# Two-layer adaptive-norm mixer transformer with dense and top-two routed expert FFNs

A Trainium2 kernel in raw Bass, and a series of changes to it. Each change is traced through the code, then its result is given.

The kernel runs two layers over three tiles of 128 tokens: adaptive norm, an attention, gated-channel and convolution mixer, then a dense feed-forward in layer 0 and eight routed experts in layer 1. The sync queue streams weight chunks into `raw`, the scalar engine rounds them into `whi`, the vector engine puts the remainder into `wlo`, and the tensor engine multiplies with both parts. Each expert gathers its rows through `perm`, runs `gate_up` and `project`, and scatters `yhi` and `ylo` back through `permT` into PSUM, from where the vector engine adds them into `f`. Many SBUF buffers are views at fixed offsets of one arena, so different names share bytes at different times. Counting semaphores such as `s_lo`, `s_pe`, `s_scm` and `s_acc` order the engines.

## The inputs

The reference program's inputs, by name, type and shape:

~~~text
x_prompt: float32 [1, 128, 1024]
x_sample: float32 [1, 256, 1024]
cache_k: float32 [1, 2, 128, 8, 64]
cache_v: float32 [1, 2, 128, 8, 64]
c: float32 [1, 1024]
c_ctx: float32 [1024]
w_ada: float32 [2, 1024, 6144]
b_ada: float32 [2, 6144]
norm_g: float32 [2, 4, 1024]
w_in: float32 [2, 1024, 2816]
w_out: float32 [2, 1024, 1024]
rpb: float32 [2, 8, 15, 31]
g_v: float32 [2, 256]
w_s: float32 [2, 4, 128, 128]
b_s: float32 [2, 4, 128]
w_conv: float32 [2, 256, 3]
w_ffn_gu: float32 [1, 1024, 5632]
w_ffn_d: float32 [1, 2816, 1024]
w_router: float32 [1, 1024, 8]
w_moe_gu: float32 [1, 8, 1024, 5632]
w_moe_d: float32 [1, 8, 2816, 1024]
~~~

## The kernel

This version passes the check below. Parts that the changes do not touch are left out, as marked.

~~~python
from contextlib import ExitStack
import concourse.bass as bass
from concourse import mybir
F32 = mybir.dt.float32
F32R = mybir.dt.float32r
I32 = mybir.dt.int32
U32 = mybir.dt.uint32
ALU = mybir.AluOpType
ACT = mybir.ActivationFunctionType
AX_X = mybir.AxisListType.X
P = 128
NT = 3
D = 1024
KT = D // P
DEPTH = 2
HD = 64
NH = 8
D_ATT, D_CM, D_CV = 512, 256, 256
D_IN = 3 * D_ATT + 2 * D_CM + 3 * D_CV
OQ, OK, OV = 0, D_ATT, 2 * D_ATT
OU = 3 * D_ATT
OVM = OU + D_CM
OB = OVM + D_CM
OC = OB + D_CV
OH = OC + D_CV
D_FF = 2816
FK = D_FF // P
NE = 8
N_MOD = 6
EPS = 1e-6
NEG = -1e30
GW = 64
KH, KW = 8, 16
NDR = 6
ROWS = 4
SCALE = HD ** -0.5
CHUNK = 2048
RAW = 3
SPL = 3
ADA_B = N_MOD * D // 512
WIN_B = 6
N_ADA, N_WIN, N_WOUT = 2 * ADA_B, 11, 4
GU_B = D_FF // 256
N_GU, N_WD = 2 * GU_B, FK // 2
N_FFN = N_GU + N_WD
ADA_SEQ = [0, 1, 2, 3, 4, 5, 10, 11, 6, 7, 8, 9]
HEAD = 4
ADA_IN_WIN = {w: HEAD + w - 1 for w in range(1, 1 + ADA_B - HEAD)}
ADA_IN_WD = {2 * i + 1: i for i in range(HEAD)}
# ... lines 50 to 63 left out
STREAM = stream()
PLACE = {c: n for n, c in enumerate(STREAM)}
EXP0 = len(STREAM)
assert EXP0 % RAW == 0 and N_FFN % RAW == 0
def turned(i):
    return sum(b // 2 not in (2, 5) for b in ADA_SEQ[:i + 1])
def mix_col(kt):
    return [OQ, OQ + 128, OQ + 256, OQ + 384, OU, OU + 128, OB, OB + 128][kt]
def build(nc, x_prompt, x_sample, cache_k, cache_v, c, c_ctx, w_ada, b_ada, norm_g, w_in, w_out, rpb,
          g_v, w_s, b_s, w_conv, w_ffn_gu, w_ffn_d, w_router, w_moe_gu, w_moe_d,
          y_prompt, y_sample, new_k, new_v, x_park, rpb_pad):
    with ExitStack() as ctx:
        ctx.enter_context(nc.allow_non_contiguous_dma(reason="a few small vectors go to columns"))
        def sb(name, shape, dt=F32):
            return ctx.enter_context(nc.sbuf_tensor(name, shape, dt))
        def sem(name):
            return ctx.enter_context(nc.semaphore(name))
# ... lines 81 to 107 left out
        def at(name, off, shape, dt=F32):
            n = 4
            for s in shape[1:]:
                n *= s
            end[0] = max(end[0], arena + off + n)
            assert arena + off + n <= nc.sbuf_usable_end, (name, arena + off + n, nc.sbuf_usable_end)
            return nc.alloc_sbuf_tensor_at(name, shape, dt, offset=arena + off)
        hf = at("hf", 0, [P, KT, NT * P])
        pr = at("pr", 0, [P, NT, D_IN])
        qT = at("qT", 33792, [P, 4, NT * P])
# ... lines 118 to 131 left out
        gate_m = at("gate_m", 74784, [P, D])
        shift = at("shift", 78912, [P, 4, P])
        win_mask = at("win_mask", 80960, [P, GW])
        hhi = at("hhi", 0, [P, FK, NT * P], F32R)
        hlo = at("hlo", 33792, [P, FK, NT * P], F32R)
        pg = at("pg", 67584, [P, NT, 256])
        perm = at("perm", 70656, [P, NT, NT * P])
        yhi = at("yhi", 0, [P, NT, D], F32R)
        ylo = at("ylo", 12288, [P, NT, D], F32R)
        junk = at("junk", 24576, [P, D])
        permT = at("permT", 76928, [P, NT, NT * P], F32R)
        wr = at("wr", 33792, [P, KT, NE])
        lg = at("lg", 34048, [P, NT, NE])
        m8 = at("m8", 34144, [P, NT, NE])
        ix = at("ix", 34240, [P, NT, NE], U32)
        ixf = at("ixf", 34336, [P, NT, NE])
        hot = at("hot", 34432, [P, NT, NE])
        ge = at("ge", 34528, [P, NT, 4])
        hot1 = at("hot1", 34624, [P, NT, NE])
        rt = at("rt", 75264, [P, NE + 1, 3, NT])
# ... lines 152 to 158 left out
        ps = ctx.enter_context(nc.psum_tensor("ps", [P, 8, 512], F32))
# ... lines 160 to 163 left out
        s_raw = [sem(f"s_raw{i}") for i in range(RAW)]
        s_hi = sem("s_hi")
        s_lo = sem("s_lo")
        s_pe = sem("s_pe")
        s_dv = sem("s_dv")
        s_ac = sem("s_ac")
        s_po = sem("s_po")
        s_sil = sem("s_sil")
        s_cs = sem("s_cs")
        s_brz = sem("s_brz")
        s_brow = [sem(f"s_brow{i}") for i in range(2)]
        s_gb = sem("s_gb")
        s_ada = sem("s_ada")
        s_modr = sem("s_modr")
        s_colmm = sem("s_colmm")
        s_modc = sem("s_modc")
        s_ss = sem("s_ss")
        s_sq = sem("s_sq")
        s_xn = sem("s_xn")
        s_tr = sem("s_tr")
        s_hf = sem("s_hf")
        s_xhi = sem("s_xhi")
        s_xlo = sem("s_xlo")
# ... lines 187 to 201 left out
        s_qk = sem("s_qk")
        s_qka = sem("s_qka")
        s_qkd = sem("s_qkd")
        s_sc = sem("s_sc")
# ... lines 206 to 226 left out
        s_back = sem("s_back")
        s_wr = sem("s_wr")
        s_bt = sem("s_bt")
        s_btc = sem("s_btc")
        s_lg = sem("s_lg")
        s_rt = sem("s_rt")
        s_rte = sem("s_rte")
        s_hot = sem("s_hot")
        s_cur = sem("s_cur")
# ... lines 236 to 242 left out
        s_glo = sem("s_glo")
        s_yhi = sem("s_yhi")
        s_ylo = sem("s_ylo")
        s_pmt = sem("s_pmt")
        s_pmc = sem("s_pmc")
        s_scm = sem("s_scm")
        s_acc = sem("s_acc")
        s_out = sem("s_out")
        N_CONST = 11
        SPLITS_IN_GATHER = {1: 1, 3: 2}
        GATHER_BANK = [6, 7, 0, 1, 2, 3, 4, 5]
        UNITS = [(t, h) for t in range(NT) for h in range(0, NH, 2)]
        NU = len(UNITS)
        def chunk_src(n):
            def rows(w, k):
                w = w.rearrange("(k p) n -> p k n", p=P)
                return [w[:, 0:k // 2, :], w[:, k // 2:k, :]], k
            kind, l, j = STREAM[n]
            b, h = divmod(j, 2)
            if kind == "ada":
                b = ADA_SEQ[b]
# ... lines 264 to 271 left out
        def ada_stage(l, i):
            return f if l and i < HEAD else stage
        def ffn_src(gu, dn, j):
            if j < N_GU:
                b, h = divmod(j, 2)
                v = gu.rearrange("(k p) n -> p k n", p=P)
                return [v[:, 4 * h:4 * h + 4, o + 256 * b:o + 256 * b + 256] for o in (0, D_FF)], 0
# ... lines 279 to 288 left out
            def __init__(self, eng, s):
                self.eng, self.s, self.n = eng, s, 0
# ... lines 291 to 294 left out
        def by_tiles(eng, T, part, e, none=None):
            with eng.If(T < 2):
                if none is not None:
                    with eng.If(T > 0):
                        part(1, e)
                    with eng.Else():
                        none()
                else:
                    part(1, e)
            with eng.Else():
                with eng.If(T < 3):
                    part(2, e)
                with eng.Else():
                    part(3, e)
        block = ctx.enter_context(nc.Block())
        @block.sync
        def _(sp):
# ... lines 312 to 325 left out
            with sp.Fori(0, NE) as e:
                gu = w_moe_gu[0, bass.ds(e, 1), :, :].rearrange("e k n -> (e k) n")
                dn = w_moe_d[0, bass.ds(e, 1), :, :].rearrange("e k n -> (e k) n")
                for j in range(N_FFN):
                    sp.wait_ge(s_lo, e * N_FFN + (EXP0 + j - RAW + 1))
                    src, k = ffn_src(gu, dn, j)
                    for to, of in zip(raw_parts(j % RAW, k), src):
                        sp.dma_start(to, of).then_inc(s_raw[j % RAW], 16)
        @block.gpsimd
        def _(pool):
# ... lines 336 to 340 left out
            def clear_brow(l, i):
                chain(pool.memset(ada_stage(l, i)[:, 2, :], 0.0))
# ... lines 343 to 379 left out
            for l in range(DEPTH):
                if l:
                    pool.wait_ge(s_tr, 2 * KT)
                    clear_brow(l, 0)
                    brow(l, 0)
# ... lines 385 to 422 left out
            pool.dma_start(x_park.rearrange("(t p) d -> p t d", p=P), x[:, :, :]).then_inc(s_park, 16)
            pool.dma_start(wr[:, :, :], w_router[0].rearrange("(k p) e -> p k e", p=P)).then_inc(s_wr, 16)
            chain(pool.memset(ones[:, :], 1.0))
            chain(pool.memset(before[:, :], 1.0))
# ... lines 427 to 432 left out
        def _(act):
            chain = Chain(act, s_ac)
            state = {"n": 0}
            def split(n, j=None):
# ... lines 437 to 441 left out
                else:
                    e = n
                    act.wait_ge(s_raw[s], e * (32 * N_FFN // RAW) + 32 * ((EXP0 + j) // RAW + 1))
                    act.wait_ge(s_pe, e * N_FFN + (EXP0 + j - SPL + 1))
                act.activation(whi[s][:, :], raw[s][:, :], ACT.Copy).then_inc(s_hi, 1)
            def upto(n):
                while state["n"] <= min(n, EXP0 + 2):
                    split(state["n"])
                    state["n"] += 1
            def rms(r, t, src, junk, width):
                act.activation(junk, src, ACT.Square, accum_out=ss[:, r, t:t + 1]).then_inc(s_ss, 1)
                act.wait_ge(s_ss, NT * r + t + 1)
                act.activation(rs[:, r, t:t + 1], ss[:, r, t:t + 1], ACT.Sqrt, bias=eps[:, 0:1], scale=1.0 / width
                               ).then_inc(s_sq, 1)
            def norm(s, l, half, n_next):
                r = 5 * l + 3 * half
                flat = hf[:, :, :].rearrange("p a n -> p (a n)")
                if s == 0:
                    act.wait_ge(s_x, 32)
                    act.wait_ge(s_const, N_CONST)
                for t in range(NT):
                    if s:
                        act.wait_ge(s_xr, NT * (s - 1) + t + 1)
                    rms(r, t, x[:, t, :], flat[:, D * t:D * t + D], D)
                upto(n_next)
                act.wait_ge(s_modc, 2 * l + half + 1)
                for kt in range(KT):
                    act.wait_ge(s_tr, KT * s + kt + 1)
                    p6 = ps[:, 6 + kt % 2, :]
                    sh, sc = modc[:, 2 * half, kt, :], modc[:, 2 * half + 1, kt, :]
                    act.activation(hf[:, kt, 0:P], p6[:, 0:P], ACT.Identity, bias=sh[:, 0:1], scale=sc[:, 0:1])
                    ins = act.activation(hf[:, kt, P:3 * P], p6[:, P:3 * P], ACT.Identity,
                                         bias=sh[:, 1:2], scale=sc[:, 1:2])
                    ins.then_inc(s_hf, 1)
            def residual(s, l, half):
                r = 5 * l + 2 + 2 * half
                flat = hf[:, :, :].rearrange("p a n -> p (a n)")
                for t in range(NT):
                    if s == 3:
                        act.wait_ge(s_acc, NT * NE + t + 1)
                        src = f[:, t, :]
                    else:
                        if t < NT - 1:
                            act.wait_ge(s_y, 2 * s + t + 1)
                        else:
                            last = ("wout", l, N_WOUT - 1) if half == 0 else ("ffn", 0, N_FFN - 1)
                            act.wait_ge(s_pe, PLACE[last] + 1)
                        src = ps[:, 2 * t:2 * t + 2, :].rearrange("p a n -> p (a n)")
                    rms(r, t, src, flat[:, D * t:D * t + D] if s < 3 else junk[:, :], D)
            def gates(s):
                for i in range(4):
                    act.wait_ge(s_gt, 4 * s + i + 1)
                    act.activation(f[:, i // 2, 512 * (i % 2):512 * (i % 2) + 512], ps[:, 6 + i % 2, :], ACT.Copy
                                   ).then_inc(s_gtc, 1)
            act.wait_ge(s_c, 32)
            chain(act.activation(sil[:, :, :], sil[:, :, :], ACT.Silu))
            act.activation(silh[:, :, :], sil[:, :, :], ACT.Copy).then_inc(s_sil, 1)
            def ahead(j, e):
                if e is None:
                    upto(PLACE["ffn", 0, j])
                else:
                    while state["j"] <= j:
                        split(e, state["j"])
                        state["j"] += 1
            def gate_up(T, k, e=None):
                state["j"] = 3
                def hi(b):
                    for i in range(2):
                        act.wait_ge(s_ht, k * 2 * GU_B + 2 * b + i + 1)
                        act.activation(hhi[:, 2 * b + i, 0:P * T], ps[:, 6 + i, 0:P * T], ACT.Copy
                                       ).then_inc(s_hhi, 1)
                for b in range(GU_B):
                    ahead(2 * b + 3, e)
                    if e is None:
                        act.wait_ge(s_pe, PLACE["ffn", 0, 2 * b + 1] + 1)
                    else:
                        act.wait_ge(s_pe, e * N_FFN + (EXP0 + 2 * b + 2))
                    if b:
                        act.wait_ge(s_ht, k * 2 * GU_B + 2 * b)
                    for t in range(T):
                        ins = act.activation(pg[:, t, :], ps[:, 2 * t + b % 2, 0:256], ACT.Silu)
                    ins.then_inc(s_sg, 1)
                    if b:
                        hi(b - 1)
                ahead(N_GU + 2, e)
                hi(GU_B - 1)
# ... lines 528 to 534 left out
            def gather_next(T, e):
                gather(T, e, SPLITS_IN_GATHER)
            def expert(T, e):
# ... lines 538 to 545 left out
                with act.If(e < NE - 1):
                    split(e + 1, 0)
                act.wait_ge(s_pe, e * N_FFN + (EXP0 + N_FFN))
                for t in range(T):
                    ins = act.activation(yhi[:, t, :], ps[:, 2 * t:2 * t + 2, :].rearrange("p a n -> p (a n)"),
                                         ACT.Copy)
                ins.then_inc(s_yhi, 1)
            upto(2 * HEAD - 3)
            for l in range(DEPTH):
                norm(2 * l, l, 0, PLACE["win", l, 0] + 1)
                for b in range(WIN_B):
                    n = PLACE["win", l, min(2 * b + 1, N_WIN - 1)]
                    upto(n + 2)
                    w = 512 if b < 5 else 256
                    for t in range(NT):
# ... lines 561 to 563 left out
                            act.wait_ge(s_pe, n + 1)
                        act.activation(pr[:, t, 512 * b:512 * b + w], ps[:, 2 * t + b % 2, 0:w], ACT.Copy
                                       ).then_inc(s_pr, 1)
                    if b == 2:
                        act.wait_ge(s_pr, NT * WIN_B * l + 9)
                        act.dma_start(new_k[0, l].rearrange("p h d -> p (h d)"), pr[:, 0, OK:OK + D_ATT]
                                      ).then_inc(s_kv, 16)
                        act.dma_start(new_v[0, l].rearrange("p h d -> p (h d)"), pr[:, 0, OV:OV + D_ATT]
                                      ).then_inc(s_kv, 16)
                    if b == 3:
                        act.wait_ge(s_pr, NT * WIN_B * l + 12)
                        act.activation(pr[:, :, OU:OU + 512], pr[:, :, OU:OU + 512], ACT.Gelu_apprx_tanh
                                       ).then_inc(s_gel, 1)
                        act.wait_ge(s_gel, l + 1)
                        for t in range(NT):
                            rms(5 * l + 1, t, pr[:, t, OVM:OVM + D_CM], f[:, t, 0:D_CM], D_CM)
                for i in range(0, 9, 2):
                    act.wait_ge(s_qk, 9 * l + i + 1)
                    if i == 8:
                        dst, w = ckT[:, :, :].rearrange("p a n -> p (a n)"), 4 * P
                    else:
                        dst, w = (qT if i < 4 else kT)[:, i % 4, :], NT * P
                    act.activation(dst, ps[:, 6 + i % 2, 0:w], ACT.Copy).then_inc(s_qka, 1)
                def exp(u):
                    w = P if UNITS[u][0] == 0 else NT * P
# ... lines 589 to 592 left out
                    for a in range(2):
                        ins = act.activation(pS[:, s, a, 0:w], pS[:, s, a, 0:w], ACT.Exp, bias=nm[:, s, 1, a:a + 1],
                                             accum_out=den[:, s, a:a + 1])
                    ins.then_inc(s_ex, 1)
# ... lines 597 to 610 left out
                n = PLACE["wout", l, N_WOUT - 1] + 2
                upto(n - 1)
                gates(2 * l)
                upto(n)
                act.wait_ge(s_kv, 32 * (l + 1))
                residual(2 * l, l, 0)
                norm(2 * l + 1, l, 1, n)
                if l == 0:
                    gate_up(NT, 0)
                    ahead(N_FFN - 1, None)
                    gates(1)
                    upto(PLACE["win", 1, 0] + 1)
                    residual(1, 0, 1)
            act.wait_ge(s_rt, 1)
            act.activation(ge[:, :, 1], ge[:, :, 0], ACT.Exp).then_inc(s_rte, 1)
            act.wait_ge(s_park, 16)
            for i in range(6):
                act.wait_ge(s_bt, i + 1)
                t, h = divmod(i, 2)
                act.activation(x[:, t, 512 * h:512 * h + 512], ps[:, 6 + i % 2, :], ACT.Copy).then_inc(s_btc, 1)
            upto(EXP0 + 2)
            act.wait_ge(s_nt, 1)
            T0 = act.value_load(ntile[0:1, 0:1], min_val=0, max_val=3)
            by_tiles(act, T0, gather, 0)
            with act.Fori(0, NE) as e:
                T = act.value_load(ntile[0:1, bass.ds(e, 1)], min_val=0, max_val=3)
                next_T = act.value_load(ntile[0:1, bass.ds(e + 1, 1)], min_val=0, max_val=3)
                by_tiles(act, T, expert, e)
                by_tiles(act, next_T, gather_next, e + 1, lambda: None)
            residual(3, 1, 1)
# ... lines 641 to 646 left out
        def _(dve):
            chain = Chain(dve, s_dv)
            state = {"n": 0}
            def split(n, j=None):
# ... lines 651 to 653 left out
                else:
                    dve.wait_ge(s_hi, n * N_FFN + (EXP0 + j + 1))
                dve.tensor_tensor(wlo[s][:, :], raw[s][:, :], whi[s][:, :].bitcast(F32), ALU.subtract
                                  ).then_inc(s_lo, 1)
            def upto(n):
                while state["n"] <= min(n, EXP0 + 2):
                    split(state["n"])
                    state["n"] += 1
            def inverse_rms(r, t):
                dve.wait_ge(s_sq, NT * r + t + 1)
                chain(dve.reciprocal(rs[:, r, t:t + 1], rs[:, r, t:t + 1]))
            def build_cs():
                for i in range(4):
                    src = silh[:, :, :].bitcast(F32) if i < 2 else sill[:, :, :]
                    g = i % 2
                    ins = dve.tensor_copy(cS[:, :, 32 * i:32 * i + 32], src[:, :, g:g + 1].to_broadcast([P, KT, 32]))
# ... lines 670 to 688 left out
            def mod_columns(l, half):
                dve.wait_ge(s_colmm, turned(ADA_B) * l + HEAD * (half + 1))
                dve.wait_ge(s_gcol, 16 * 2 * DEPTH)
                m = 2 * half
                src = [ps[:, 7, 16 * i:16 * i + 16].rearrange("p (k g) -> p k g", g=2) for i in (m, m + 1)]
                dve.tensor_copy(modc[:, m, :, :], src[0])
                for g in range(2):
                    ins = dve.scalar_tensor_tensor(out=modc[:, m + 1, :, g], in0=src[1][:, :, g], scalar=1.0,
                                                   in1=gcol[:, l, half, :], op0=ALU.add, op1=ALU.mult)
                ins.then_inc(s_modc, 1)
            def norm(s, l, half):
                r = 5 * l + 3 * half
                for t in range(NT):
                    inverse_rms(r, t)
                    dve.tensor_scalar(f[:, t, :], x[:, t, :], rs[:, r, t:t + 1], None, ALU.mult).then_inc(s_xn, 1)
                if s == 0:
                    mod_columns(0, 0)
                for kt in range(KT if s < 3 else 0):
                    dve.wait_ge(s_hf, KT * s + kt + 1)
                    dve.tensor_copy(xhi[:, kt, :], hf[:, kt, :]).then_inc(s_xhi, 1)
                    dve.wait_ge(s_xhi, KT * s + kt + 1)
                    dve.tensor_tensor(xlo[:, kt, :], hf[:, kt, :], xhi[:, kt, :].bitcast(F32), ALU.subtract
                                      ).then_inc(s_xlo, 1)
            def residual(s, l, half):
                r = 5 * l + 2 + 2 * half
                for t in range(NT):
                    g = min(t, 1)
                    inverse_rms(r, t)
                    if s == 3:
                        dve.wait_ge(s_gt, 12 + g + 1)
                        dve.wait_ge(s_back, 16)
                        y, z1 = f[:, t, :], f[:, t, :]
                        gate = ps[:, 2 * g:2 * g + 2, :].rearrange("p a n -> p (a n)")
                    else:
                        dve.wait_ge(s_gtc, 4 * s + 4)
                        y, z1 = ps[:, 2 * t:2 * t + 2, :].rearrange("p a n -> p (a n)"), f[:, 2, :]
                        gate = f[:, g, :]
                    chain(dve.scalar_tensor_tensor(out=z1, in0=y, scalar=rs[:, r, t:t + 1], in1=gate,
                                                   op0=ALU.mult, op1=ALU.mult))
                    dve.tensor_tensor(x[:, t, :], x[:, t, :], z1, ALU.add).then_inc(s_xr, 1)
# ... lines 729 to 737 left out
            def choose(e):
                dve.tensor_copy(cur[:, :, :], rt[:, e, :, :] if isinstance(e, int) else
                                rt[:, bass.ds(e, 1), :, :].rearrange("p e i t -> p (e i) t")).then_inc(s_cur, 1)
                dve.wait_ge(s_cur, e + 1)
                for t in range(NT):
                    ins = dve.tensor_scalar(perm[:, t, :], iota[:, :], cur[:, 1, t:t + 1],
                                            cur[:, 2, t:t + 1], ALU.is_equal, ALU.mult)
                ins.then_inc(s_perm, 1)
            def gate_up(T, k, e=None):
                state["j"] = 3
                def lo(b):
                    for i in range(2):
                        dve.wait_ge(s_hhi, k * 2 * GU_B + 2 * b + i + 1)
                        dve.tensor_tensor(hlo[:, 2 * b + i, 0:P * T], ps[:, 6 + i, 0:P * T],
                                          hhi[:, 2 * b + i, 0:P * T].bitcast(F32), ALU.subtract).then_inc(s_hlo, 1)
                for b in range(GU_B):
                    ahead(2 * b + 3, e)
                    dve.wait_ge(s_sg, k * GU_B + b + 1)
                    for t in range(T):
                        ins = dve.tensor_tensor(pg[:, t, :], pg[:, t, :], ps[:, 2 * t + b % 2, 256:512], ALU.mult)
                    ins.then_inc(s_pm, 1)
                    if b:
                        lo(b - 1)
                    if e is not None and b == 3:
                        dve.wait_ge(s_pmt, e * NT + NT)
                        choose(e + 1)
                ahead(N_GU + 2, e)
                lo(GU_B - 1)
# ... lines 766 to 772 left out
            def gather_next(T, e):
                gather(T, e, SPLITS_IN_GATHER)
# ... lines 775 to 787 left out
            for l in range(DEPTH):
# ... lines 789 to 826 left out
                def tap(j):
                    return wcb[:, :, j].rearrange("p (a c) -> p a c", a=1).to_broadcast([P, NT, D_CV])
# ... lines 829 to 870 left out
                for kt in range(KT):
                    dve.wait_ge(s_mhi, KT * l + kt + 1)
                    dve.tensor_tensor(xlo[:, kt, :], ps[:, 6 + kt % 2, 0:384], xhi[:, kt, :].bitcast(F32),
                                      ALU.subtract).then_inc(s_mlo, 1)
                upto(PLACE["wout", l, N_WOUT - 1] + 2)
                residual(2 * l, l, 0)
                norm(2 * l + 1, l, 1)
                if l == 0:
                    dve.wait_ge(s_cvd, 1)
                    build_cs()
                    gate_up(NT, 0)
                    for j in range(N_GU, N_FFN):
                        ahead(j, None)
                        if j - N_GU in ADA_IN_WD:
                            ada(1, ADA_IN_WD[j - N_GU])
                        if j - N_GU == max(ADA_IN_WD):
                            mod_columns(1, 0)
                    upto(PLACE["win", 1, 0] + 1)
                    residual(1, 0, 1)
            dve.wait_ge(s_tr, 4 * KT)
            for t in range(NT):
                dve.memset(f[:, t, :], 0.0).then_inc(s_acc, 1)
            dve.wait_ge(s_lg, 1)
            chain(dve.tensor_copy(lg[:, :, :], ps[:, 0:NT, 0:NE]))
            for t in range(NT):
                ins = dve.max(m8[:, t, :], lg[:, t, :])
            chain(ins)
            dve.tensor_tensor(ge[:, :, 0], m8[:, :, 1], m8[:, :, 0], ALU.subtract).then_inc(s_rt, 1)
            for t in range(NT):
                ins = dve.max_index(ix[:, t, :], m8[:, t, :], lg[:, t, :])
            chain(ins)
# ... lines 902 to 906 left out
            chain(dve.memset(rt[:, NE, :, :], 0.0))
            dve.tensor_tensor(by_expert[:, 2], hot[:, :, :], hot1[:, :, :], ALU.add).then_inc(s_hot, 1)
            dve.wait_ge(s_rte, 1)
            chain(dve.tensor_scalar(ge[:, :, 2], ge[:, :, 1], 1.0, None, ALU.add))
            chain(dve.reciprocal(ge[:, :, 2], ge[:, :, 2]))
            chain(dve.tensor_tensor(ge[:, :, 3], ge[:, :, 1], ge[:, :, 2], ALU.mult))
            chain(dve.tensor_tensor(hot[:, :, :], hot[:, :, :], ge[:, :, 2:3].to_broadcast([P, NT, NE]), ALU.mult))
            chain(dve.tensor_tensor(hot1[:, :, :], hot1[:, :, :], ge[:, :, 3:4].to_broadcast([P, NT, NE]), ALU.mult))
            chain(dve.tensor_tensor(by_expert[:, 0], hot[:, :, :], hot1[:, :, :], ALU.add))
            upto(EXP0 + 2)
            dve.wait_ge(s_pos, 1)
            chain(dve.tensor_copy(by_expert[:, 1], ps[:, 0:NT, 64:64 + NE]))
            chain(dve.memset(ntile[:, :], 0))
            chain(dve.tensor_scalar(cnt[:, :], ps[:, 3, 0:NE], float(P), None, ALU.is_gt))
            chain(dve.tensor_scalar(lg[:, 0, :], ps[:, 3, 0:NE], float(2 * P), 1.0, ALU.is_gt, ALU.add))
            dve.tensor_tensor(ntile[:, 0:NE], cnt[:, :], lg[:, 0, :], ALU.add).then_inc(s_nt, 1)
            choose(0)
            dve.wait_ge(s_nt, 1)
            T0 = dve.value_load(ntile[0:1, 0:1], min_val=0, max_val=3)
            by_tiles(dve, T0, gather, 0)
            with dve.Fori(0, NE) as e:
                T = dve.value_load(ntile[0:1, bass.ds(e, 1)], min_val=0, max_val=3)
                next_T = dve.value_load(ntile[0:1, bass.ds(e + 1, 1)], min_val=0, max_val=3)
                by_tiles(dve, T, expert, e)
                by_tiles(dve, next_T, gather_next, e + 1, lambda: dve.sem_inc(s_glo, KT))
                dve.tensor_copy(gate_e[:, :], rt[:, bass.ds(e, 1), 0, :].rearrange("p e t -> p (e t)")
                                ).then_inc(s_gte, 1)
                dve.wait_ge(s_gte, e + 1)
                for t in range(NT):
                    dve.wait_ge(s_scm, e * NT + t + 1)
                    dve.scalar_tensor_tensor(out=f[:, t, :], in0=ps[:, 2 * t:2 * t + 2, :].rearrange("p a n -> p (a n)"),
                                             scalar=gate_e[:, t:t + 1], in1=f[:, t, :], op0=ALU.mult, op1=ALU.add
                                             ).then_inc(s_acc, 1)
            residual(3, 1, 1)
        @block.tensor
        def _(pe):
            def pe_done(ins):
                ins.then_inc(s_pe, 1)
# ... lines 945 to 951 left out
            def ada_turn(l, i):
                mod, h = divmod(ADA_SEQ[i], 2)
                if mod in (2, 5):
                    return
                m = [0, 1, None, 2, 3][mod]
                pe.wait_ge(s_modr, ADA_B * l + i + 1)
                for j in range(4):
                    o = 16 * m + 2 * (4 * h + j)
                    a = 512 * (i % 2) + P * j
                    ins = pe.matmul(ps[:, 7, o:o + 2], ada_stage(l, i)[:, 0, a:a + P], sel[:, :],
                                    start=True, stop=True)
                ins.then_inc(s_colmm, 1)
            def ada(l, i):
# ... lines 965 to 968 left out
                for h in range(2):
# ... lines 970 to 972 left out
                    for k in range(4):
                        a = cS[:, 4 * h + k, :]
                        pe.matmul(ps[:, 6, :], a, hi[:, k, :], start=(h == 0 and k == 0), stop=False)
                        ins = pe.matmul(ps[:, 6, :], a, lo[:, k, :], start=False, stop=(h == 1 and k == 3))
                    pe_done(ins)
                if i not in (0, HEAD):
                    ada_turn(l, i - 1)
                if i == HEAD - 1:
                    ada_turn(l, i)
            def norm(s):
                for kt in range(KT):
                    if kt == 1 and s % 2 == 0:
                        pe.wait_ge(s_modc, s + 1)
                    if kt >= 2:
                        pe.wait_ge(s_hf, KT * s + kt - 1)
                    for t in range(NT):
                        if kt == 0:
                            pe.wait_ge(s_xn, NT * s + t + 1)
                        ins = pe.transpose(ps[:, 6 + kt % 2, P * t:P * t + P], f[:, t, P * kt:P * kt + P], ident[:, :])
                    ins.then_inc(s_tr, 1)
            def win(l):
                for b in range(WIN_B):
                    if b >= 2:
                        pe.wait_ge(s_pr, NT * WIN_B * l + NT * (b - 1))
                    w, kk = (512, 4) if b < 5 else (256, 8)
                    for h in range(2 if b < 5 else 1):
                        n = PLACE["win", l, 2 * b + h]
                        pe.wait_ge(s_lo, n + 1)
                        hi, lo = halves(n, kk)
                        for t in range(NT):
                            for k in range(kk):
                                kt = 4 * h + k
                                if t == 0:
                                    pe.wait_ge(s_xlo, KT * 2 * l + kt + 1)
                                a = P * t
                                last = kt == KT - 1
                                ins = three(ps[:, 2 * t + b % 2, 0:w], xhi[:, kt, a:a + P], xlo[:, kt, a:a + P],
                                            hi[:, k, :], lo[:, k, :], kt == 0, last)
                            if last and t < NT - 1:
                                ins.then_inc(s_win, 1)
                        pe_done(ins)
                        if 2 * b + h in ADA_IN_WIN:
                            ada(l, ADA_IN_WIN[2 * b + h])
                        if 2 * b + h == max(ADA_IN_WIN) + 1:
                            ada_turn(l, ADA_B - 1)
            def mixer(l):
                pe.wait_ge(s_pr, NT * WIN_B * l + 13)
                pe.wait_ge(s_ld[l][1], 16)
                for h in range(4):
                    ins = pe.transpose(ps[:, 0, P * h:P * h + P], ws[:, h, :], ident[:, :])
                ins.then_inc(s_wsp, 1)
                pe.wait_ge(s_modc, 2 * l + 2)
                for i in range(9):
                    if i >= 2:
                        pe.wait_ge(s_qka if i % 2 == 0 else s_qkd, (5 if i % 2 == 0 else 4) * l + i // 2)
                    if i == 8:
                        pe.wait_ge(s_ld[l][4], 16)
                        for j in range(4):
                            ins = pe.transpose(ps[:, 6, P * j:P * j + P], ck[:, P * j:P * j + P], ident[:, :])
                    else:
                        o = OQ + P * i if i < 4 else OK + P * (i - 4)
                        for t in range(NT):
                            ins = pe.transpose(ps[:, 6 + i % 2, P * t:P * t + P], pr[:, t, o:o + P], ident[:, :])
                    ins.then_inc(s_qk, 1)
                pe.wait_ge(s_vn, l + 1)
                pe.wait_ge(s_wst, l + 1)
                pe.wait_ge(s_pr, NT * WIN_B * (l + 1))
                for t in range(NT):
                    for h in range(4):
                        ins = pe.matmul(ps[:, t, 64 * h:64 * h + 64], wsT[:, h, :],
                                        pr[:, t, OVM + 64 * h:OVM + 64 * h + 64], start=True, stop=True)
                ins.then_inc(s_mix, 1)
                pe.wait_ge(s_z, l + 1)
                for t in range(NT):
                    near = [(0, 0, t), (1, 256, t)]
                    if t == 1:
                        near.append((3, 256, 2))
                    if t == 2:
                        near.insert(1, (2, 0, 1))
                    for i, o, src in near:
                        start = i < 2
                        stop = not ((t == 1 and i == 1) or (t == 2 and i == 0))
                        ins = pe.matmul(ps[:, 3 + t, o:o + 256], shift[:, i, :], z[:, src, :], start=start, stop=stop)
                ins.then_inc(s_sh, 1)
                pe.wait_ge(s_qka, 5 * (l + 1))
                pe.wait_ge(s_qkd, 4 * (l + 1))
                pe.wait_ge(s_cm, l + 1)
                pe.wait_ge(s_cvd, l + 1)
                pe.wait_ge(s_ld[l][5], 16)
                def score(u):
                    t, h = UNITS[u]
                    j = h // 2
# ... lines 1065 to 1076 left out
                def turn(u):
# ... lines 1078 to 1080 left out
                    for a in range(2):
                        for j in range(1 if UNITS[u][0] == 0 else NT):
                            ins = pe.transpose(ps[:, 4 + a, P * j:P * j + P], pS[:, u % 4, a, P * j:P * j + P],
                                               ident[:, :])
                    ins.then_inc(s_pt, 1)
                def value(u):
# ... lines 1087 to 1141 left out
            def gates(s, gate):
                for i in range(4):
                    if i >= 2:
                        pe.wait_ge(s_gtc, 4 * s + i - 1)
                    ins = pe.matmul(ps[:, 6 + i % 2, :], selb[:, i // 2, :],
                                    gate[:, 512 * (i % 2):512 * (i % 2) + 512], start=True, stop=True)
                    ins.then_inc(s_gt, 1)
            def last_gates():
                pe.wait_ge(s_acc, NT * NE + NT)
                for g in range(2):
                    for h in range(2):
# ... lines 1153 to 1163 left out
            def gate_up(T, k, e=None):
                def wait_lo(j):
                    if e is None:
                        pe.wait_ge(s_lo, PLACE["ffn", 0, j] + 1)
                    else:
                        pe.wait_ge(s_lo, e * N_FFN + (EXP0 + j + 1))
                def place(j):
                    return PLACE["ffn", 0, j] if e is None else j
                for b in range(GU_B):
                    if b >= 2:
                        pe.wait_ge(s_pm, k * GU_B + b - 1)
                    if b == 1 and e is not None:
                        pe.wait_ge(s_pmc, e * NT + NT)
                        if T < NT:
                            pe.sem_inc(s_pmt, NT - T)
                    for h in range(2):
                        wait_lo(2 * b + h)
                        hi, lo = halves(place(2 * b + h), 4)
                        for t in range(T):
                            if e is not None and b == 0 and h == 0:
                                pe.wait_ge(s_acc, e * NT + t + 1)
                            for kk in range(4):
                                kt = 4 * h + kk
                                ins = three(ps[:, 2 * t + b % 2, :], xhi[:, kt, P * t:P * t + P],
                                            xlo[:, kt, P * t:P * t + P], hi[:, kk, :], lo[:, kk, :],
                                            kt == 0, kt == KT - 1)
                        pe_done(ins)
                    if b:
                        turn(T, k, b - 1)
            def project(T, k, e=None):
                def wait(q):
                    if e is None:
                        pe.wait_ge(s_lo, PLACE["ffn", 0, N_GU + q] + 1)
                    else:
                        pe.wait_ge(s_lo, e * N_FFN + (EXP0 + N_GU + q + 1))
                    pe.wait_ge(s_hlo, k * 2 * GU_B + 2 * q + 2)
                def between(q):
                    if q == 0:
                        turn(T, k, GU_B - 1)
                    if e is None and q in ADA_IN_WD:
                        if q == min(ADA_IN_WD):
                            pe.wait_ge(s_hlo, 2 * GU_B)
                        ada(1, ADA_IN_WD[q])
                    if e is None and q == max(ADA_IN_WD) + 1:
                        pe.wait_ge(s_modc, 3)
                        gates(1, gate_f)
                def even_banks():
                    pe.wait_ge(s_pm, (k + 1) * GU_B)
                if e is None:
                    down(T, hhi, hlo, lambda q: PLACE["ffn", 0, N_GU + q], FK, wait, s_y, between,
                         even_banks)
                else:
                    down(T, hhi, hlo, lambda q: N_GU + q, FK, wait, None, between, even_banks)
# ... lines 1217 to 1226 left out
            def expert(T, e):
                pe.wait_ge(s_glo, e * KT + KT)
                for t in range(T):
                    if t >= 2:
                        pe.wait_ge(s_pmc, e * NT + 1)
                    for i in range(NT):
                        ins = pe.transpose(ps[:, 6 + t % 2, P * i:P * i + P], perm[:, i, P * t:P * t + P], ident[:, :])
                    ins.then_inc(s_pmt, 1)
                gate_up(T, e + 1, e)
                project(T, e + 1, e)
            def scatter(T, e):
                pe.wait_ge(s_acc, e * NT + NT)
                pe.wait_ge(s_ylo, e + 1)
                for i in range(NT):
# ... lines 1241 to 1251 left out
                norm(2 * l)
                win(l)
                mixer(l)
                wout(l)
                norm(2 * l + 1)
                if l == 0:
                    pe.wait_ge(s_xlo, KT * 2)
                    gate_up(NT, 0)
                    project(NT, 0)
            pe.wait_ge(s_wr, 16)
            pe.wait_ge(s_hf, KT * 4)
            for t in range(NT):
                for kt in range(KT):
                    ins = pe.matmul(ps[:, t, 0:NE], hf[:, kt, P * t:P * t + P], wr[:, kt, :],
                                    start=(kt == 0), stop=(kt == KT - 1))
            ins.then_inc(s_lg, 1)
            for i in range(6):
                t, h = divmod(i, 2)
                if i >= 2:
                    pe.wait_ge(s_btc, i - 1)
                for j in range(4):
                    ins = pe.transpose(ps[:, 6 + i % 2, P * j:P * j + P], hf[:, 4 * h + j, P * t:P * t + P], ident[:, :])
                ins.then_inc(s_bt, 1)
            pe.wait_ge(s_hot, 1)
            pe.wait_ge(s_tri, 1)
            for t in range(NT):
                for i in range(t + 1):
                    pe.matmul(ps[:, t, 64:64 + NE], ones[:, :] if i < t else before[:, :], rt[:, 0:NE, 2, i],
                              start=(i == 0), stop=(i == t))
            for t in range(NT):
                ins = pe.matmul(ps[:, 3, 0:NE], ones[:, :], rt[:, 0:NE, 2, t], start=(t == 0), stop=(t == NT - 1))
            ins.then_inc(s_pos, 1)
            pe.wait_ge(s_btc, 6)
            pe.wait_ge(s_nt, 1)
            T0 = pe.value_load(ntile[0:1, 0:1], min_val=0, max_val=3)
            by_tiles(pe, T0, gather, 0)
            with pe.Fori(0, NE) as e:
                T = pe.value_load(ntile[0:1, bass.ds(e, 1)], min_val=0, max_val=3)
# ... lines 1290 to 1294 left out
_INS = ['x_prompt', 'x_sample', 'cache_k', 'cache_v', 'c', 'c_ctx', 'w_ada', 'b_ada', 'norm_g', 'w_in', 'w_out',
        'rpb', 'g_v', 'w_s', 'b_s', 'w_conv', 'w_ffn_gu', 'w_ffn_d', 'w_router', 'w_moe_gu', 'w_moe_d']
_OUTS = [(1, P, D), (1, 2 * P, D), (1, DEPTH, P, NH, HD), (1, DEPTH, P, NH, HD)]
def kernel(**inputs):
# ... lines 1299 to 1303 left out
    for name in _INS:
        a = _np.ascontiguousarray(inputs[name])
        arrays[f"in_{name}_dram"] = a
        args.append(nc.dram_tensor(f"in_{name}_dram", a.shape, mybir.dt.from_np(a.dtype), kind="ExternalInput").ap())
    for i, shape in enumerate(_OUTS):
        args.append(nc.dram_tensor(f"out_{i}_dram", shape, F32, kind="ExternalOutput").ap())
    args.append(nc.dram_tensor("x_park", (NT * P, D), F32, kind="Internal").ap())
    args.append(nc.dram_tensor("rpb_pad", (DEPTH, 7 * NH, GW, 127), F32, kind="Internal").ap())
# ... lines 1312 to 1315 left out
~~~

## The check

Each version is built for the chip and then run in the instruction-level simulator with its race detector on. The run must end, and the outputs must be finite and agree with the reference within bounds. A version can fail by a data race (a PSUM bank conflict among them), a semaphore race, a deadlock, NaN or inf, wrong values, a read of memory that it has not written, or a refusal by the build. The simulator fills memory that was never written with NaN and refuses most reads of bytes that still belong to an earlier tile.

## Change 1, to the kernel above

~~~diff
--- before.py
+++ after.py
@@ -138,7 +138,6 @@
         perm = at("perm", 70656, [P, NT, NT * P])
         yhi = at("yhi", 0, [P, NT, D], F32R)
         ylo = at("ylo", 12288, [P, NT, D], F32R)
-        junk = at("junk", 24576, [P, D])
         permT = at("permT", 76928, [P, NT, NT * P], F32R)
         wr = at("wr", 33792, [P, KT, NE])
         lg = at("lg", 34048, [P, NT, NE])
@@ -249,7 +248,7 @@
         s_acc = sem("s_acc")
         s_out = sem("s_out")
         N_CONST = 11
-        SPLITS_IN_GATHER = {1: 1, 3: 2}
+        SPLITS_IN_GATHER = {2: 1, 5: 2}
         GATHER_BANK = [6, 7, 0, 1, 2, 3, 4, 5]
         UNITS = [(t, h) for t in range(NT) for h in range(0, NH, 2)]
         NU = len(UNITS)
@@ -478,7 +477,7 @@
                 flat = hf[:, :, :].rearrange("p a n -> p (a n)")
                 for t in range(NT):
                     if s == 3:
-                        act.wait_ge(s_acc, NT * NE + t + 1)
+                        act.wait_ge(s_acc, NT * NE + NT)
                         src = f[:, t, :]
                     else:
                         if t < NT - 1:
@@ -487,7 +486,7 @@
                             last = ("wout", l, N_WOUT - 1) if half == 0 else ("ffn", 0, N_FFN - 1)
                             act.wait_ge(s_pe, PLACE[last] + 1)
                         src = ps[:, 2 * t:2 * t + 2, :].rearrange("p a n -> p (a n)")
-                    rms(r, t, src, flat[:, D * t:D * t + D] if s < 3 else junk[:, :], D)
+                    rms(r, t, src, flat[:, D * t:D * t + D], D)
             def gates(s):
                 for i in range(4):
                     act.wait_ge(s_gt, 4 * s + i + 1)
@@ -621,13 +620,13 @@
                     gates(1)
                     upto(PLACE["win", 1, 0] + 1)
                     residual(1, 0, 1)
-            act.wait_ge(s_rt, 1)
-            act.activation(ge[:, :, 1], ge[:, :, 0], ACT.Exp).then_inc(s_rte, 1)
             act.wait_ge(s_park, 16)
             for i in range(6):
                 act.wait_ge(s_bt, i + 1)
                 t, h = divmod(i, 2)
                 act.activation(x[:, t, 512 * h:512 * h + 512], ps[:, 6 + i % 2, :], ACT.Copy).then_inc(s_btc, 1)
+            act.wait_ge(s_rt, 1)
+            act.activation(ge[:, :, 1], ge[:, :, 0], ACT.Exp).then_inc(s_rte, 1)
             upto(EXP0 + 2)
             act.wait_ge(s_nt, 1)
             T0 = act.value_load(ntile[0:1, 0:1], min_val=0, max_val=3)
@@ -887,9 +886,6 @@
                             mod_columns(1, 0)
                     upto(PLACE["win", 1, 0] + 1)
                     residual(1, 0, 1)
-            dve.wait_ge(s_tr, 4 * KT)
-            for t in range(NT):
-                dve.memset(f[:, t, :], 0.0).then_inc(s_acc, 1)
             dve.wait_ge(s_lg, 1)
             chain(dve.tensor_copy(lg[:, :, :], ps[:, 0:NT, 0:NE]))
             for t in range(NT):
@@ -913,7 +909,6 @@
             chain(dve.tensor_tensor(hot[:, :, :], hot[:, :, :], ge[:, :, 2:3].to_broadcast([P, NT, NE]), ALU.mult))
             chain(dve.tensor_tensor(hot1[:, :, :], hot1[:, :, :], ge[:, :, 3:4].to_broadcast([P, NT, NE]), ALU.mult))
             chain(dve.tensor_tensor(by_expert[:, 0], hot[:, :, :], hot1[:, :, :], ALU.add))
-            upto(EXP0 + 2)
             dve.wait_ge(s_pos, 1)
             chain(dve.tensor_copy(by_expert[:, 1], ps[:, 0:NT, 64:64 + NE]))
             chain(dve.memset(ntile[:, :], 0))
@@ -921,6 +916,9 @@
             chain(dve.tensor_scalar(lg[:, 0, :], ps[:, 3, 0:NE], float(2 * P), 1.0, ALU.is_gt, ALU.add))
             dve.tensor_tensor(ntile[:, 0:NE], cnt[:, :], lg[:, 0, :], ALU.add).then_inc(s_nt, 1)
             choose(0)
+            for t in range(NT):
+                dve.memset(f[:, t, :], 0.0).then_inc(s_acc, 1)
+            upto(EXP0 + 2)
             dve.wait_ge(s_nt, 1)
             T0 = dve.value_load(ntile[0:1, 0:1], min_val=0, max_val=3)
             by_tiles(dve, T0, gather, 0)
~~~

The change drops `junk` so the last `residual` squares into `flat` after a wait for all of `s_acc`, shifts the splits in `gather`, and moves the router's Exp, the clearing of `f` and one `upto` later. Two things are to be checked: whether `scatter` has finished reading `yhi` before `flat` is written, and whether `f` is cleared only after its last transposes and before any accumulation.

`hf` and `yhi` both start at arena offset 0, so `flat[:, D * t:D * t + D]` is the 4096 bytes per partition of `yhi[:, t, :]`. Each accumulation into `f` waits `dve.wait_ge(s_scm, e * NT + t + 1)` and adds one to `s_acc`. Three memsets and 24 accumulations make 27, which is `NT * NE + NT`. Reaching it needs `s_scm` at 24, the last tile of the eighth `scatter`. Matmuls complete in program order, as the TensorE page of the Trainium skill states, so `yhi` has been read in full before the first Square.

The last transposes of `f` are in `norm(3)`, and the router matmuls that raise `s_lg` follow them on the tensor queue. The moved memsets stand behind `s_lg` and `s_pos`. `scatter` for `e = 0` waits for `s_acc` at 3, so no accumulation precedes the clearing.

The transposes counted by `s_bt` stand behind `s_wr`, `s_hf` and `s_btc`, none of which waits on the Exp, so the later Exp closes no circle. `s_nt` is raised before the moved `upto`, whose `s_hi` increments the scalar engine makes before it waits on `s_nt`. The shifted splits keep their order on both engines, and the scalar engine's `expert` has already waited for the `s_pe` counts that they need.

Verdict: it passes the check.

Result: the version passed the check.

## Change 2, on top of change 1

~~~diff
--- before.py
+++ after.py
@@ -886,6 +886,9 @@
                             mod_columns(1, 0)
                     upto(PLACE["win", 1, 0] + 1)
                     residual(1, 0, 1)
+            dve.wait_ge(s_tr, 4 * KT)
+            for t in range(NT):
+                dve.memset(f[:, t, :], 0.0).then_inc(s_acc, 1)
             dve.wait_ge(s_lg, 1)
             chain(dve.tensor_copy(lg[:, :, :], ps[:, 0:NT, 0:NE]))
             for t in range(NT):
@@ -1256,20 +1259,20 @@
                     pe.wait_ge(s_xlo, KT * 2)
                     gate_up(NT, 0)
                     project(NT, 0)
+            for i in range(6):
+                t, h = divmod(i, 2)
+                pe.wait_ge(s_hf, KT * 4)
+                if i >= 2:
+                    pe.wait_ge(s_btc, i - 1)
+                for j in range(4):
+                    ins = pe.transpose(ps[:, 6 + i % 2, P * j:P * j + P], hf[:, 4 * h + j, P * t:P * t + P], ident[:, :])
+                ins.then_inc(s_bt, 1)
             pe.wait_ge(s_wr, 16)
-            pe.wait_ge(s_hf, KT * 4)
             for t in range(NT):
                 for kt in range(KT):
                     ins = pe.matmul(ps[:, t, 0:NE], hf[:, kt, P * t:P * t + P], wr[:, kt, :],
                                     start=(kt == 0), stop=(kt == KT - 1))
             ins.then_inc(s_lg, 1)
-            for i in range(6):
-                t, h = divmod(i, 2)
-                if i >= 2:
-                    pe.wait_ge(s_btc, i - 1)
-                for j in range(4):
-                    ins = pe.transpose(ps[:, 6 + i % 2, P * j:P * j + P], hf[:, 4 * h + j, P * t:P * t + P], ident[:, :])
-                ins.then_inc(s_bt, 1)
             pe.wait_ge(s_hot, 1)
             pe.wait_ge(s_tri, 1)
             for t in range(NT):
~~~

The change adds a clearing of `f` with `s_acc` increments ahead of the `s_lg` wait, and puts the six groups of transposes of `hf` before the router matmuls on the tensor engine. Two things are to be checked: whether the transposes into banks 6 and 7 follow the last reads of those banks, and whether every wait on `s_acc` still stands for the write it guards.

The scalar engine reads banks 6 and 7 in `norm(3)` and raises `s_hf` once per `kt`. `pe.wait_ge(s_hf, KT * 4)` asks for 32, all eight steps of the fourth norm. From `i = 2` on, `s_btc` at `i - 1` stands for the copy out of the bank used two steps earlier. The transposes follow the last reads of their banks.

The added memsets raise `s_acc` by 3, and the memsets after `choose(0)` raise it by 3 more. It stands at 6 before any accumulation, while every wait counts on 3. In `gate_up`, `pe.wait_ge(s_acc, e * NT + t + 1)` guards bank `2 * t + b % 2`. For `e = 1`, `t = 0` it asks for 4, meant as expert 0's first accumulation, and the memsets alone meet it. The entry wait for `s_glo` at 16 cannot stand in, because the vector engine runs `gather_next` before its accumulations.

The tensor engine can therefore write bank 0 for expert 1 while the vector engine's `scalar_tensor_tensor` still reads bank 0 for expert 0. The PSUM page of the Trainium skill gives this pairing as a collision error with wrong data.

Verdict: it fails with a data race.

Result: the version failed with a data race.

~~~text
PsumBankConflict: PSUM bank conflict (core 0): PE WRITE(ps) and the earlier DVE READ(ps) both use PSUM bank 0, partitions 0-31, and nothing orders them: the earlier instruction is DVE instruction #658 and engine PE is only synchronized with DVE instructions through #656. Two engines may not access one 2048-byte PSUM bank within the same 32-partition quadrant at the same time, reads included and whether or not their bytes overlap (here partitions 0-127 on DVE and 0-127 on PE): the bank is one single-ported RAM per partition and the hardware does not arbitrate. On trn2 the NEFF runs to completion and NRT reports TRAINIUM_NC_ERROR_TYPE_PSUM_COLLISION (NRT_EXEC_COMPLETED_WITH_ERR, code 1004), a colliding read can return corrupted data and a colliding Activation or DVE write is mostly dropped; measured for every pairing of a PE write, an Activation read or write and a DVE read or write in one block, clean across quadrants and across banks. Order the two with a semaphore wait, or put them on different banks. (neuron-cc's scheduler fences such pairs, in a pass concourse does not run; Tile serializes the accesses to each PSUM bank.)
[cut]
~~~

## Change 3, to the kernel above

~~~diff
--- before.py
+++ after.py
@@ -138,7 +138,6 @@
         perm = at("perm", 70656, [P, NT, NT * P])
         yhi = at("yhi", 0, [P, NT, D], F32R)
         ylo = at("ylo", 12288, [P, NT, D], F32R)
-        junk = at("junk", 24576, [P, D])
         permT = at("permT", 76928, [P, NT, NT * P], F32R)
         wr = at("wr", 33792, [P, KT, NE])
         lg = at("lg", 34048, [P, NT, NE])
@@ -487,7 +486,7 @@
                             last = ("wout", l, N_WOUT - 1) if half == 0 else ("ffn", 0, N_FFN - 1)
                             act.wait_ge(s_pe, PLACE[last] + 1)
                         src = ps[:, 2 * t:2 * t + 2, :].rearrange("p a n -> p (a n)")
-                    rms(r, t, src, flat[:, D * t:D * t + D] if s < 3 else junk[:, :], D)
+                    rms(r, t, src, flat[:, D * t:D * t + D], D)
             def gates(s):
                 for i in range(4):
                     act.wait_ge(s_gt, 4 * s + i + 1)
~~~

The change removes the `junk` buffer and lets the last `residual` put its squares into `flat`, a view of `hf`, as the other calls do. Two things are to be checked: whether the bytes of `flat` are no longer read through `yhi` when each Square writes them, and whether the wait on `s_acc` for tile `t` covers every access that this write must follow.

`hf` and `yhi` both lie at arena offset 0, so the Square for `t = 0` writes the 4096 bytes per partition of `yhi[:, 0, :]`. In `expert`, `yhi` is indexed by the expert's row tile, while `f` and `s_scm` count token tiles. The transposes of `perm[:, i, P * t:P * t + P]` set all three token tiles `i` beside row tile `t`, and `ntile` is at least 1. Each of the three token tiles of `scatter` therefore contracts over `yhi[:, 0, :]`.

`s_acc` holds 3 from the memsets and 21 from the first seven experts. The wait `NT * NE + t + 1` for `t = 0` is 25, met by the eighth expert's first accumulation, which itself waited for `s_scm` at 22. The products for token tiles 1 and 2 raise `s_scm` to 23 and 24, and this wait covers neither.

The scalar engine thus writes squares through `hf` while the tensor engine still has `yhi[:, 0, :]` to read for later token tiles. That read meets bytes that now belong to `hf`; on a chip the squares could be multiplied in as expert output.

Verdict: it reads memory that it has not written, or goes out of bounds.

Result: the version read memory that it had not written, or went out of bounds.

~~~text
RuntimeError: Attempt to read data for sbuf tensor yhi_73 (id: 59) accessed memory that's potentially conflicting with
  - hf_49 (line 114, 
~~~

## Change 4, to the kernel above

~~~diff
--- before.py
+++ after.py
@@ -628,6 +628,8 @@
                 act.wait_ge(s_bt, i + 1)
                 t, h = divmod(i, 2)
                 act.activation(x[:, t, 512 * h:512 * h + 512], ps[:, 6 + i % 2, :], ACT.Copy).then_inc(s_btc, 1)
+            act.wait_ge(s_rt, 1)
+            act.activation(ge[:, :, 1], ge[:, :, 0], ACT.Exp).then_inc(s_rte, 1)
             upto(EXP0 + 2)
             act.wait_ge(s_nt, 1)
             T0 = act.value_load(ntile[0:1, 0:1], min_val=0, max_val=3)
@@ -887,9 +889,6 @@
                             mod_columns(1, 0)
                     upto(PLACE["win", 1, 0] + 1)
                     residual(1, 0, 1)
-            dve.wait_ge(s_tr, 4 * KT)
-            for t in range(NT):
-                dve.memset(f[:, t, :], 0.0).then_inc(s_acc, 1)
             dve.wait_ge(s_lg, 1)
             chain(dve.tensor_copy(lg[:, :, :], ps[:, 0:NT, 0:NE]))
             for t in range(NT):
~~~

The change adds a wait on `s_rt` and an Exp into `ge[:, :, 1]` after the copies into `x`, and removes the clearing of `f` ahead of the `s_lg` wait. Two things are to be checked: whether each write of `ge[:, :, 1]` is ordered against its readers, and whether `f` starts at zero and `s_acc` reaches the counts waited for.

The first Exp remains: it waits for `s_rt` at 1, writes `ge[:, :, 1]` and raises `s_rte`. After `dve.wait_ge(s_rte, 1)` the vector engine reads `ge[:, :, 1]` twice, into `ge[:, :, 2]` and then in the multiply into `ge[:, :, 3]`. The added Exp writes `ge[:, :, 1]` again behind `s_rt` at 1, a count raised before both reads. The copies ahead of it wait on `s_bt`, whose transposes stand behind `s_wr`, `s_hf` and `s_btc`, none of which waits for the multiply. Nothing orders the second write after the multiply's read, which is a data race on `ge`. Both Exps take `ge[:, :, 0]`, so on a chip this rewrite alone would store the same bits.

With the memsets gone, `f` still holds the values that `norm(3)` transposed, and `s_acc` starts at 0. `gate_up` for `e = 0` waits for `s_acc` at 1. The accumulations that raise it wait for `s_scm` from `scatter`, which needs that expert's output and itself waits for `s_acc` at 3. This second fault closes a circle in the expert loop. The added Exp stands ahead of that loop on the scalar queue, so the race is met first.

Verdict: it fails with a data race.

Result: the version failed with a data race.

~~~text
RaceCondition: Single-core race (core 0)
WRITE(ge_83) without proper synchronization with prior op READ(ge_83) which is DVE instruction #550, but this WRITE is only synchronized with DVE instructions through #539.
Prior Instruction I-4468 : DVE TensorTensor wait:S[s_dv]>=136 out=[dt.float32@ge_83_set+3:[[12, 128], [4, 3]]] in=[dt.float32@ge_83_set+1:[[12, 128], [4, 3]], dt.float32@ge_83_set+2:[[12, 128], [4, 3]]] op=AluOpType.mult  update:S[s_dv]++1
Current Instruction I-2048 : ACT Activation wait:S[s_rt]>=1 out=[dt.float32@ge_83_set+1:[[12, 128], [4, 3]]] in=[dt.float32@ge_83_set:[[12, 128], [4, 3]], 0, 1, 0] func=ActivationFunctionType.Exp  update:S[s_rte]++1
~~~

## Change 5, on top of change 1

~~~diff
--- before.py
+++ after.py
@@ -36,6 +36,7 @@
 SCALE = HD ** -0.5
 CHUNK = 2048
 RAW = 3
+X_AFTER = 5
 SPL = 3
 ADA_B = N_MOD * D // 512
 WIN_B = 6
@@ -138,6 +139,7 @@
         perm = at("perm", 70656, [P, NT, NT * P])
         yhi = at("yhi", 0, [P, NT, D], F32R)
         ylo = at("ylo", 12288, [P, NT, D], F32R)
+        junk = at("junk", 24576, [P, D])
         permT = at("permT", 76928, [P, NT, NT * P], F32R)
         wr = at("wr", 33792, [P, KT, NE])
         lg = at("lg", 34048, [P, NT, NE])
@@ -169,10 +171,8 @@
         s_po = sem("s_po")
         s_sil = sem("s_sil")
         s_cs = sem("s_cs")
-        s_brz = sem("s_brz")
         s_brow = [sem(f"s_brow{i}") for i in range(2)]
         s_gb = sem("s_gb")
-        s_ada = sem("s_ada")
         s_modr = sem("s_modr")
         s_colmm = sem("s_colmm")
         s_modc = sem("s_modc")
@@ -569,7 +569,7 @@
                                       ).then_inc(s_kv, 16)
                         act.dma_start(new_v[0, l].rearrange("p h d -> p (h d)"), pr[:, 0, OV:OV + D_ATT]
                                       ).then_inc(s_kv, 16)
-                    if b == 3:
+                    if b == 4:
                         act.wait_ge(s_pr, NT * WIN_B * l + 12)
                         act.activation(pr[:, :, OU:OU + 512], pr[:, :, OU:OU + 512], ACT.Gelu_apprx_tanh
                                        ).then_inc(s_gel, 1)
@@ -620,13 +620,13 @@
                     gates(1)
                     upto(PLACE["win", 1, 0] + 1)
                     residual(1, 0, 1)
+            act.wait_ge(s_rt, 1)
+            act.activation(ge[:, :, 1], ge[:, :, 0], ACT.Exp).then_inc(s_rte, 1)
             act.wait_ge(s_park, 16)
             for i in range(6):
                 act.wait_ge(s_bt, i + 1)
                 t, h = divmod(i, 2)
                 act.activation(x[:, t, 512 * h:512 * h + 512], ps[:, 6 + i % 2, :], ACT.Copy).then_inc(s_btc, 1)
-            act.wait_ge(s_rt, 1)
-            act.activation(ge[:, :, 1], ge[:, :, 0], ACT.Exp).then_inc(s_rte, 1)
             upto(EXP0 + 2)
             act.wait_ge(s_nt, 1)
             T0 = act.value_load(ntile[0:1, 0:1], min_val=0, max_val=3)
@@ -977,6 +977,12 @@
                     ada_turn(l, i - 1)
                 if i == HEAD - 1:
                     ada_turn(l, i)
+            def logits(kt):
+                for t in range(NT):
+                    ins = pe.matmul(ps[:, t, 0:NE], hf[:, kt, P * t:P * t + P], wr[:, kt, :],
+                                    start=(kt == 0), stop=(kt == KT - 1))
+                if kt == KT - 1:
+                    ins.then_inc(s_lg, 1)
             def norm(s):
                 for kt in range(KT):
                     if kt == 1 and s % 2 == 0:
@@ -988,6 +994,14 @@
                             pe.wait_ge(s_xn, NT * s + t + 1)
                         ins = pe.transpose(ps[:, 6 + kt % 2, P * t:P * t + P], f[:, t, P * kt:P * kt + P], ident[:, :])
                     ins.then_inc(s_tr, 1)
+                    if s == 3 and kt >= 2:
+                        if kt == 2:
+                            pe.wait_ge(s_wr, 16)
+                        logits(kt - 2)
+                if s == 3:
+                    for kt in (KT - 2, KT - 1):
+                        pe.wait_ge(s_hf, KT * s + kt + 1)
+                        logits(kt)
             def win(l):
                 for b in range(WIN_B):
                     if b >= 2:
@@ -1041,6 +1055,7 @@
                                         pr[:, t, OVM + 64 * h:OVM + 64 * h + 64], start=True, stop=True)
                 ins.then_inc(s_mix, 1)
                 pe.wait_ge(s_z, l + 1)
+                pe.wait_ge(s_qka, 5 * (l + 1))
                 for t in range(NT):
                     near = [(0, 0, t), (1, 256, t)]
                     if t == 1:
@@ -1050,7 +1065,7 @@
                     for i, o, src in near:
                         start = i < 2
                         stop = not ((t == 1 and i == 1) or (t == 2 and i == 0))
-                        ins = pe.matmul(ps[:, 3 + t, o:o + 256], shift[:, i, :], z[:, src, :], start=start, stop=stop)
+                        ins = pe.matmul(ps[:, 4 + t, o:o + 256], shift[:, i, :], z[:, src, :], start=start, stop=stop)
                 ins.then_inc(s_sh, 1)
                 pe.wait_ge(s_qka, 5 * (l + 1))
                 pe.wait_ge(s_qkd, 4 * (l + 1))
@@ -1256,20 +1271,20 @@
                     pe.wait_ge(s_xlo, KT * 2)
                     gate_up(NT, 0)
                     project(NT, 0)
+            for i in range(6):
+                t, h = divmod(i, 2)
+                pe.wait_ge(s_hf, KT * 4)
+                if i >= 2:
+                    pe.wait_ge(s_btc, i - 1)
+                for j in range(4):
+                    ins = pe.transpose(ps[:, 6 + i % 2, P * j:P * j + P], hf[:, 4 * h + j, P * t:P * t + P], ident[:, :])
+                ins.then_inc(s_bt, 1)
             pe.wait_ge(s_wr, 16)
-            pe.wait_ge(s_hf, KT * 4)
             for t in range(NT):
                 for kt in range(KT):
                     ins = pe.matmul(ps[:, t, 0:NE], hf[:, kt, P * t:P * t + P], wr[:, kt, :],
                                     start=(kt == 0), stop=(kt == KT - 1))
             ins.then_inc(s_lg, 1)
-            for i in range(6):
-                t, h = divmod(i, 2)
-                if i >= 2:
-                    pe.wait_ge(s_btc, i - 1)
-                for j in range(4):
-                    ins = pe.transpose(ps[:, 6 + i % 2, P * j:P * j + P], hf[:, 4 * h + j, P * t:P * t + P], ident[:, :])
-                ins.then_inc(s_bt, 1)
             pe.wait_ge(s_hot, 1)
             pe.wait_ge(s_tri, 1)
             for t in range(NT):
~~~

The change adds router matmuls inside `norm`, reorders the later router work, moves the Gelu and the `shift` matmuls' banks, adds `X_AFTER` and `junk`, and drops two semaphores. Two things are to be checked: whether the readers of the `shift` results use the banks now written, and whether `s_lg` orders every matmul into `ps[:, t, 0:NE]` before the copy to `lg`.

The `shift` matmuls now write `ps[:, 4 + t, o:o + 256]`, banks 4, 5 and 6, where the version it starts from wrote banks 3, 4 and 5. The diff touches no line that reads these results, so their reader still takes 3, 4 and 5 after `s_sh`. Bank 3 holds what `win` left there for `t = 1`: columns 0 to 255 from `b = 5` and 256 to 511 from `b = 3`. Token tile 0 gets those leftovers, tile 1 gets tile 0's shifted rows, and tile 2 gets tile 1's.

`logits` raises `s_lg` to 1 at `kt = 7`, after full sums over `kt`. The later router matmuls stand behind transposes that wait for `s_btc` up to 4. The scalar engine now waits on `s_rt` before its first copy, and `s_rt` follows the copy to `lg`. That copy reads the finished first sums and precedes the second set, so the router is intact.

All the misplaced banks have been written and are read after `s_sh`, so neither NaN nor a race marks the error. The convolution term is wrong in both layers, and the outputs, including layer 1's keys and values, take finite wrong values.

Verdict: it gives wrong values.

Result: the version gave wrong values.

~~~text
output 0 (1, 128, 1024): relative error 7.617e-02 (under 2e-2 is asked for); farthest at (0, 15, 795): 2.9721949100494385 for -2.431917428970337
output 1 (1, 256, 1024): relative error 9.390e-02 (under 2e-2 is asked for); farthest at (0, 161, 479): 1.0085902214050293 for -4.6535749435424805
output 2 (1, 2, 128, 8, 64): relative error 2.477e-02 (under 2e-2 is asked for); farthest at (0, 1, 126, 4, 16): 0.16201159358024597 for -0.42643338441848755
output 3 (1, 2, 128, 8, 64): relative error 2.465e-02 (under 2e-2 is asked for); farthest at (0, 1, 87, 6, 0): 1.8562839031219482 for 1.2790488004684448
~~~

## Change 6, to the kernel above

~~~diff
--- before.py
+++ after.py
@@ -249,7 +249,7 @@
         s_acc = sem("s_acc")
         s_out = sem("s_out")
         N_CONST = 11
-        SPLITS_IN_GATHER = {1: 1, 3: 2}
+        SPLITS_IN_GATHER = {2: 1, 5: 2}
         GATHER_BANK = [6, 7, 0, 1, 2, 3, 4, 5]
         UNITS = [(t, h) for t in range(NT) for h in range(0, NH, 2)]
         NU = len(UNITS)
@@ -478,7 +478,7 @@
                 flat = hf[:, :, :].rearrange("p a n -> p (a n)")
                 for t in range(NT):
                     if s == 3:
-                        act.wait_ge(s_acc, NT * NE + t + 1)
+                        act.wait_ge(s_acc, NT * NE + NT)
                         src = f[:, t, :]
                     else:
                         if t < NT - 1:
~~~

The change moves the two entries of `SPLITS_IN_GATHER` to later steps and makes the last `residual` wait for the full `s_acc` count before each Square. Two things are to be checked: whether both splits still occur once, in the order that the `s_hi` and `s_lo` counts assume, and whether `s_acc` reaches `NT * NE + NT` without depending on that `residual`.

Both the scalar and the vector `gather_next` pass the same `SPLITS_IN_GATHER`. A gather has `KT` = 8 steps, the amount by which `s_glo` advances per expert, so keys 2 and 5 both occur, and the values 1 and 2 keep their order. They follow `split(e + 1, 0)` and precede `gate_up`, which starts at `state["j"] = 3`, so `s_hi` still counts chunks 0, 1, 2, 3.

The scalar splits wait for `s_pe` at `(e + 1) * 33 + EXP0 - 1` and `(e + 1) * 33 + EXP0`. `expert` has already waited for the second count before copying `yhi`. The sync queue loads these chunks once `s_lo` reaches the same two counts, which `project` needed for its last chunk. The vector splits need only `s_hi` from the same steps, so neither split waits on a later gather step.

For `s_acc`, the memsets give 3 and the vector engine's `Fori` loop gives 3 for each of 8 experts, 27 in all, equal to `NT * NE + NT`. All 24 accumulations come before the vector engine's own `residual(3, 1, 1)`, and the scalar engine has left its expert loop before this wait. The count is reached without any Square of that `residual`.

Verdict: it passes the check.

Result: the version passed the check.
